# A change to a kernel

A Trainium2 kernel in Tile. Each change is traced through the code before it is run; then its result is given, and at the end why.

## The inputs

From the reference program:

~~~python
D_MODEL = 1024
BATCH = 1
SEQ = 256
DEPTH = 2
N_MIXERS = 2
N_A = (DEPTH + 1) // 2
N_B = DEPTH // 2
SSM_EXPAND = 2
D_INNER = SSM_EXPAND * D_MODEL
SSM_HEAD_DIM = 64
SSM_HEADS = D_INNER // SSM_HEAD_DIM
SSM_GROUPS = 8
SSM_HPG = SSM_HEADS // SSM_GROUPS
SSM_STATE = 128
CONV_K = 4
CONV_DIM = D_INNER + 2 * SSM_GROUPS * SSM_STATE
SSM_IN_DIM = D_INNER + CONV_DIM + SSM_HEADS
NORM_GROUP = D_INNER // SSM_GROUPS
CHUNK = 128
DT_MIN = 0.001
DT_MAX = 0.1
MLA_HEADS = 16
Q_LORA = 384
KV_LORA = 256
QK_NOPE = 64
QK_ROPE = 32
V_DIM = 64
QK_DIM = QK_NOPE + QK_ROPE
MLA_IN_DIM = Q_LORA + KV_LORA + QK_ROPE
ROPE_THETA = 10000.0
Q_BLOCK = 128
D_FF = 2816
EPS = 1e-6
N_A_LAYERS = DEPTH // 2
N_B_LAYERS = DEPTH - N_A_LAYERS
CONV_WIDTH = 3
N_HEADS = 8
HEAD_DIM = 64
ATT_WIDTH = N_HEADS * HEAD_DIM
RMS_EPS = 1e-6
_drawn_inputs = setup_inputs
def setup_inputs(seed=0):
    out = dict(first_inputs(seed))
    for name, value in second_inputs(seed + 1).items():
        if name != "x":
            out[name + "_2"] = value
    return out
def setup_inputs(seed=0):
    import zlib
    import numpy as np
    out = dict(_drawn_inputs(seed))
    spreads = {}
    factors = {'mla_q_a_norm': 7.234,
     'mla_kv_a_norm': 4.603,
     'mla_q_norm': 7.662,
     'mla_k_norm': 7.533,
     'norm_a_2': 3.686,
     'norm_kv_2': 8.0,
     'norm_b_2': 8.0,
     'norm_f_2': 2.858}
    for name, (base, spread) in spreads.items():
        noise = np.random.default_rng([zlib.crc32(name.encode()), seed]).standard_normal(out[name].shape)
        drawn = base * np.exp(spread * noise) if base else spread * noise
        out[name] = __import__('jax').numpy.asarray(drawn.astype(out[name].dtype))
    for name, factor in factors.items():
        out[name] = (out[name] * factor).astype(out[name].dtype)
    return out
~~~

## The kernel

This version passes the check below. Parts that the changes do not touch are left out, as marked.

~~~python
import math
from contextlib import ExitStack
import numpy as np
import concourse.bass as bass
import concourse.tile as tile
from concourse import mybir
F32 = mybir.dt.float32
F32R = mybir.dt.float32r
I32 = mybir.dt.int32
AF = mybir.ActivationFunctionType
ALU = mybir.AluOpType
PSUM = bass.MemoryType.PSUM
P = 128
T = 256
D = 1024
KD = D // P
DFF = 2816
# ... lines 18 to 23 stand in the diff
QL = 384
KVL = 256
ROPE = 32
QSCALE = 96 ** -0.5
# ... lines 28 to 38 stand in the diff
        at[name] = off
        off += n
    return at, off
VEC_SPEC = [
    ("norm_w", 48), ("norm_a", 8), ("norm_kv", 8), ("norm_b", 8), ("norm_f", 8),
    ("conv_w", 128), ("conv_b", 32), ("ssm_norm", 16), ("ssm_d", 16), ("conv_a", 24),
    ("q_a", 3), ("kv_a", 2), ("qn", 1), ("kn", 1), ("qr", 32), ("kr", 32),
    ("dt_bias", 32), ("a_log", 32), ("freq", 16),
]
# ... lines 48 to 54 stand in the diff
    expo = (np.arange(0, ROPE, 2, dtype=np.float32) / np.float32(ROPE)).astype(np.float64)
    return np.tile((1.0 / (10000.0 ** expo)).astype(np.float32), (P, 1))
def _trunc(v, bits):
    m, e = math.frexp(v)
    return math.ldexp(math.floor(m * 2 ** bits), e - bits)
TWO_PI = 2.0 * math.pi
PI2_1 = _trunc(TWO_PI, 13)
# ... lines 62 to 64 left out
class Pair:
    def __init__(self, hi, lo):
        self.hi, self.lo = hi, lo
    def __getitem__(self, idx):
        return Pair(self.hi[idx], self.lo[idx])
class Block:
    def __init__(self, nc, tc, ctx, a):
        self.nc, self.tc, self.a = nc, tc, a
        e = ctx.enter_context
        self.cp = e(tc.tile_pool(name="cp", bufs=1))
        self.sp = e(tc.tile_pool(name="sp", bufs=2))
        self.pp = e(tc.tile_pool(name="pp", bufs=2, space=PSUM))
        self.vec = self.cp.tile([P, NVEC], F32, name="vec")
        self.cst = self.cp.tile([P, NCST], F32R, name="cst")
# ... lines 79 to 81 left out
        self.split = {}
        self.n_load = self.n_prep = self.n_take = 0
        self.hooks = []
        self.ahead = SPLIT
    def act_t(self, name, cols=2 * T, dt=F32):
        return self.sp.tile([P, cols], dt, name=name, tag="act", bufs=28)
    def t1(self, name, cols=T, dt=F32):
        return self.sp.tile([P, cols], dt, name=name, tag="t1", bufs=6)
    def t2(self, name, cols=2 * T, dt=F32):
        return self.sp.tile([P, cols], dt, name=name, tag="t2", bufs=10)
# ... lines 92 to 98 stand in the diff
        return self.pp.tile([P, 512], F32, name=name, tag="acc", bufs=4)
    def dn(self, name):
        return self.pp.tile([P, 512], F32, name=name, tag="dn", bufs=2)
    def st(self, name):
        return self.pp.tile([P, 512], F32, name=name, tag="st", bufs=2)
    def v(self, name, i=0, n=1):
        o = VEC[name] + i
        return self.vec[:, o:o + n]
    def cr(self, name, i=0, n=P):
        o = CST[name] + i
        return self.cst[:, o:o + n]
    def c(self, name, i=0, n=P):
        return self.cr(name, i, n).bitcast(F32)
    def mm(self, out, lhsT, rhs, start=True, stop=True):
        self.nc.tensor.matmul(out, lhsT=lhsT, rhs=rhs, start=start, stop=stop)
    def mm3(self, out, a, b, start, stop):
        self.mm(out, a.hi, b.hi, start, False)
        self.mm(out, a.hi, b.lo, False, False)
        self.mm(out, a.lo, b.hi, False, stop)
    def halves(self, t, name, gain=None):
        nc = self.nc
        n = t.shape[-1]
        hi, lo = self.act_t(name + "h", n, F32R), self.act_t(name + "l", n, F32R)
        self.split_into(hi, lo, t, gain)
        return Pair(hi, lo)
    def split_into(self, hi, lo, t, gain=None):
        if gain is None:
            self.nc.scalar.activation(hi, t, AF.Copy)
            self.nc.vector.tensor_tensor(lo, t, hi.bitcast(F32), op=ALU.subtract)
            return
        self.nc.scalar.activation(hi, t, AF.Copy, scale=gain)
        self.stt(lo, t, gain, hi.bitcast(F32), ALU.mult, ALU.subtract)
    def mul(self, out, a, b):
        self.nc.vector.tensor_tensor(out, a, b, op=ALU.mult)
    def stt(self, out, a, s, b, op0, op1):
        self.nc.vector.scalar_tensor_tensor(out=out, in0=a, scalar=s, in1=b, op0=op0, op1=op1)
    def plan(self, key, src, kt, cols, rep=1):
        self.loads.append((key, src, kt, cols, rep))
    def load_next(self, step=8):
        for part in self.load_parts(step):
            part()
    def load_parts(self, step):
# ... lines 141 to 143 left out
        t = self.sp.tile([P, CHUNK], F32, name=f"w{self.n_load}", tag="raw", bufs=RAW)
# ... lines 145 to 148 left out
        def part(k):
            e = min(k + step, kt)
            self.nc.sync.dma_start(out=view[:, k:e], in_=srcv[:, k:e])
        return [lambda k=k: part(k) for k in range(0, kt, step)]
    def prep_next(self, step=1024):
        if self.n_prep < len(self.loads):
            for part in self.prep_parts(step):
                part()
            self.load_next()
    def prep_parts(self, step):
# ... lines 159 to 161 left out
        hi = self.sp.tile([P, CHUNK], F32R, name=f"h{i}", tag="whi", bufs=SPLIT)
        lo = self.sp.tile([P, CHUNK], F32R, name=f"l{i}", tag="wlo", bufs=SPLIT)
        n = kt * cols
        self.n_prep += 1
        def part(o):
            e = min(o + step, n)
            self.split_into(hi[:, o:e], lo[:, o:e], raw[:, o:e])
        def repeated():
            r4 = raw[:, :n].rearrange("p (k c) -> p k c", c=cols)[:, :, None, :].to_broadcast([P, kt, rep, cols])
            h4, l4 = (t[:, :n * rep].rearrange("p (k r c) -> p k r c", r=rep, k=kt) for t in (hi, lo))
            self.nc.scalar.activation(h4, r4, AF.Copy)
            self.nc.vector.tensor_tensor(l4, r4, h4.bitcast(F32), op=ALU.subtract)
        self.split[i] = Pair(*(t[:, :n * rep].rearrange("p (k c) -> p k c", k=kt) for t in (hi, lo)))
        return [lambda o=o: part(o) for o in range(0, n, step)] if rep == 1 else [repeated]
    def behind(self, instructions):
        stack = ExitStack()
        for i in instructions:
            stack.enter_context(self.tc.issue_after(i.ins))
        return stack
# ... lines 181 to 189 left out
        self.gains = gains
# ... lines 191 to 206 left out
    def norm_square(self, m, pool=False):
# ... lines 208 to 215 left out
        elif m == KD - 1 and not self.gains:
# ... lines 217 to 224 left out
    def col_stat(self, ps, sq):
        for c in range(2):
            self.mm(ps[:, c:c + 1], sq[:, c * P:(c + 1) * P], self.c("ones", 0, 1))
    def ms_of(self, ps, n, scale):
        ms = self.small("ms", n)
        self.nc.vector.tensor_scalar(ms, ps, scale, EPS, op0=ALU.mult, op1=ALU.add)
# ... lines 231 to 238 left out
    def spread(self, ps, r, cols=(0, 1)):
        for c in range(2):
            k = cols[c]
            self.nc.tensor.transpose(ps[:, c * P:(c + 1) * P], r[:, k:k + 1].to_broadcast([P, P]), self.c("ident"))
    def norm_spread(self):
        ps = self.st("bc")
        self.spread(ps, self.rt)
        self.rbc = self.sp.tile([P, T], F32, name="rbc", tag="rbc", bufs=2)
        self.nc.scalar.activation(self.rbc, ps[:, :T], AF.Copy)
# ... lines 248 to 252 left out
    def rb2(self, r):
        return r[:, None, :].to_broadcast([P, 2, T])
    def prologue(self):
        nc = self.nc
        self.halfs = self.cp.tile([P, 2], F32, name="halfs")
        nc.gpsimd.memset(self.halfs, -0.5)
        self.halfpi = self.cp.tile([P, 1], F32, name="halfpi")
# ... lines 260 to 262 left out
        for m, part in zip(range(0, KD, 2), self.load_parts(2)):
            t = self.cp.tile([P, 2 * T], F32, name=f"x{m}")
            nc.sync.dma_start(out=self.v2(t), in_=self.a["xT"][m * P:(m + 2) * P, :].rearrange("(k p) t -> p k t", p=P))
            part()
            self.x += [t[:, :T], t[:, T:]]
        for _ in range(RAW - 1):
            self.load_next()
        self.constants()
    def constants(self):
        nc = self.nc
        one, none, zero = self.t1("one"), self.t1("none"), self.t1("zero")
        for t, value in ((one, 1.0), (none, -1.0), (zero, 0.0)):
            nc.gpsimd.memset(t[:, :P], value)
        def keep(name, src, pattern, base, mult, op, fill=0.0, i=0, n=P):
            nc.gpsimd.affine_select(out=self.cr(name, i, n), in_=src[:, :n], pattern=pattern, base=base,
                                    channel_multiplier=mult, compare_op=op, fill=fill)
        col = [[-1, P]]
        row = [[1, P]]
        nc.gpsimd.tensor_copy(self.cr("ones"), one[:, :P])
        keep("ident", one, col, 0, 1, ALU.is_equal)
        keep("after", one, col, 0, 1, ALU.is_gt)
# ... lines 284 to 289 stand in the diff
                if name == "bias_a":
                    keep(name, zero, col, 0, 1, ALU.is_ge, NEG, i)
                else:
                    keep(name, zero, row, 0, -1, ALU.is_gt, NEG, i)
    def first_norm(self, gains):
        self.norm_start(gains)
        for m, part in zip(range(0, KD, 2), self.prep_parts(512)):
            self.norm_split(m)
            self.norm_split(m + 1)
            part()
        self.load_next()
        for m in range(KD):
            self.norm_square(m, m % 2 == 1)
        self.hooks = self.norm_hooks()
    def rope_tables(self):
# ... lines 305 to 310 left out
        self.mul(self.c2(ang), self.v("freq", 0, 16)[:, None, :].to_broadcast([P, 2, 16]),
                 pos[:, :, None].to_broadcast([P, 2, 16]))
# ... lines 313 to 315 left out
        def nearest(out, src, f):
            nc.vector.tensor_scalar(out, src, f, ROUND, op0=ALU.mult, op1=ALU.add)
            nc.vector.tensor_scalar(out, out, ROUND, None, op0=ALU.subtract)
        def less(kk, f):
            self.stt(ang, kk, -f, ang, ALU.mult, ALU.add)
        nearest(k, ang, 1.0 / TWO_PI)
        nearest(kh, k, 1.0 / 1024.0)
        self.stt(kl, kh, -1024.0, k, ALU.mult, ALU.add)
# ... lines 324 to 337 left out
        nc.scalar.activation(cos, ab, AF.Sin, scale=-1.0, bias=self.halfpi)
        self.rope_tab = {}
        for name in ("qr", "kr"):
            own, other = (self.cp.tile([P, 64], F32, name=name + n) for n in ("own", "other"))
            for h in range(2):
                def half(t, i):
                    return t.rearrange("p (c r) -> p c r", c=2)[:, :, i * 16:(i + 1) * 16]
                gain = self.v(name, h * 16, 16)[:, None, :].to_broadcast([P, 2, 16])
                self.mul(half(own, h), self.c2(cos), gain)
                self.stt(half(other, 1 - h), self.c2(sin), 1.0 if h == 0 else -1.0, gain, ALU.mult, ALU.mult)
            self.rope_tab[name] = (own, other)
        self.gqk = self.cp.tile([P, 1], F32, name="gqk")
        nc.gpsimd.memset(self.gqk, 1.0)
        self.mul(self.gqk[0:64], self.v("qn")[0:64], self.v("kn")[0:64])
    def c2(self, t):
        return t.rearrange("p (c f) -> p c f", c=2)
    def plan_out(self, key, src, nk, mc=2):
        for q in range(KD // mc):
            for k0 in range(0, nk, 8):
                n = min(8, nk - k0)
                self.plan((key, q, k0), src[k0 * P:(k0 + n) * P, q * mc * P:(q + 1) * mc * P], n, mc * P)
    def plan_ffn(self, i, j):
        a = self.a
        for c0 in range(0, DFF, 256):
            self.plan(("g", i, j, c0), a["ffn_w_gate"][i, j][:, c0:c0 + 256], KD, 256)
# ... lines 363 to 374 left out
    def ffn(self, i, j, gains, extra=None):
# ... lines 376 to 378 left out
        for pr in range(KF // 2):
            c0 = pr * 256
            pa, pb = self.acc("pg"), self.acc("pu")
# ... lines 382 to 391 left out
        for _ in self.project_out(("d", i, j), hid, KF, 0, gains, scale=0.5, by=self.rbc):
            pass
    def project_out(self, key, src, nk, late, gains, scale=1.0, by=None, mid=None, mc=2):
        self.norm_start(gains)
        chunks = range(0, nk, 8)
        for q in range(KD // mc):
            banks = [self.acc("po") for _ in range(mc)]
            order = list(range(nk))
            if q == 0 and late:
                w = {k0: self.take((key, q, k0)) for k0 in chunks}
                groups = [order[:nk - late], order[nk - late:]]
            else:
                w = {}
                groups = [order[k0:k0 + 8] for k0 in chunks]
            for ks in groups:
                if not w or ks[0] // 8 * 8 not in w:
                    w[ks[0] // 8 * 8] = self.take((key, q, ks[0] // 8 * 8))
                if mid and q == 0 and ks is groups[-1]:
                    mid()
                for m in range(mc):
                    for k in ks:
                        self.mm3(banks[m][:, :T], w[k // 8 * 8](k % 8, m * P, (m + 1) * P), src[k],
                                 k == order[0], k == order[-1])
            for i in range(mc):
                m = q * mc + i
                if by is None:
                    self.stt(self.x[m], banks[i][:, :T], scale, self.x[m], ALU.mult, ALU.add)
                else:
                    t = self.t1("res")
                    self.stt(t, banks[i][:, :T], scale, by, ALU.mult, ALU.mult)
                    self.nc.vector.tensor_tensor(self.x[m], t, self.x[m], op=ALU.add)
                self.norm_add(m)
                yield m
        self.hooks = self.norm_hooks()
    def plan_mamba(self):
        w = self.a["ssm_w_in"]
        self.plan("mdt", w[:, 6144:6176], KD, 32)
        for c0 in [4096 + i * 256 for i in range(8)] + [b + i * 256 for i in range(8) for b in (2048, 0)]:
            self.plan(("mi", c0), w[:, c0:c0 + 256], KD, 256)
        self.plan_out("mo", self.a["ssm_w_out"], 16)
    def mamba(self, gains):
        nc = self.nc
        xw = self.xw[0]
        ea = self.cp.tile([P, 32], F32, name="ea")
        nc.scalar.activation(ea, self.v("a_log", 0, 32), AF.Exp)
        wdt = self.take("mdt")
        pdt = self.dn("pdt")
        for k in range(KD):
            self.mm3(pdt[0:32, :T], wdt(k, 0, 32), xw[k], k == 0, k == KD - 1)
        self.run_hook()
        def dt_path():
            zt = self.t1("zt")
            nc.scalar.activation(zt[0:32, :], pdt[0:32, :T], AF.Copy)
            pdtt = self.dn("pdtt")
            for c in range(2):
                nc.tensor.transpose(pdtt[:, c * 32:(c + 1) * 32], zt[0:32, c * P:(c + 1) * P], self.c("ident")[0:32, 0:32])
            z = self.cp.tile([P, 64], F32, name="zdt")
            for c in range(2):
                self.stt(z[:, c * 32:(c + 1) * 32], pdtt[:, c * 32:(c + 1) * 32], self.rt[:, c:c + 1],
# ... lines 451 to 454 left out
            nc.scalar.activation(ex, ab, AF.Exp, scale=-1.0)
# ... lines 456 to 460 left out
            q2 = self.small("q2", 64)
            g.tensor_tensor(q2, q, q, op=ALU.mult)
            p = self.small("p", 64)
            g.tensor_scalar(p, q2, 1.0 / 17.0, None, op0=ALU.mult)
            for i in range(7, 0, -1):
                g.tensor_scalar(p, p, 1.0 / (2 * i + 1), None, op0=ALU.add)
                g.tensor_tensor(p, p, q2, op=ALU.mult)
# ... lines 468 to 470 left out
            dt = self.cp.tile([P, 64], F32, name="dt")
            g.tensor_scalar(p, p, 2.0, None, op0=ALU.mult)
            g.tensor_tensor(dt, p, z, op=ALU.add)
            dta = self.cp.tile([P, 64], F32, name="dta")
            nea = self.small("nea", 32)
            g.tensor_scalar(nea, ea, -1.0, None, op0=ALU.mult)
            for c in range(2):
                g.tensor_tensor(dta[:, c * 32:(c + 1) * 32], dt[:, c * 32:(c + 1) * 32], nea, op=ALU.mult)
            pe = self.dn("pe")
# ... lines 480 to 490 stand in the diff
            y = self.t1("yc")
            nc.scalar.activation(y, xr, AF.Identity, scale=self.v("conv_w", 3 * 32 + j), bias=self.v("conv_b", j))
            pool = POOLTAP(j)
            if pool:
                x3 = self.t1("x3")
                nc.gpsimd.tensor_tensor(x3, xr, self.v("conv_w", j).to_broadcast([P, T]), op=ALU.mult)
            for s in (1, 2) if pool else (1, 2, 3):
                self.stt(y[:, s:], xr[:, :T - s], self.v("conv_w", (3 - s) * 32 + j), y[:, s:], ALU.mult, ALU.add)
# ... lines 499 to 503 left out
        def b_tok(i):
            ps = self.st("pbt")
            for q in range(2):
                nc.tensor.transpose(ps[:, q * P:(q + 1) * P], bt[2 * i + q][:, :P], self.c("ident"))
            if i % 2 == 0:
                btok[i] = self.act_t("btok")
                btok[i + 1] = btok[i][:, T:]
            nc.scalar.activation(btok[i][:, :T], ps[:, :T], AF.Copy)
        def x_tok(g):
            ps = self.st("pxt")
            for c in range(2):
                for q in range(2):
                    nc.tensor.transpose(ps[:, (2 * c + q) * P:(2 * c + q + 1) * P],
# ... lines 517 to 522 stand in the diff
            self.pair_in(("mi", c0), ps, xw)
            after()
            both = self.act_t("xbc")
            for q in range(2):
                o = both[:, q * T:(q + 1) * T]
                conv_tile(ps[:, q * T:(q + 1) * T], (c0 - 2048) // P + q, o)
                (bt if 4096 <= c0 < 5120 else ct if c0 >= 5120 else xs).append(o)
        dt = dta = dte = None
        for i in range(8):
            conv_chunk(4096 + i * 256)
            if i == 0:
                dt, dta, dte = dt_path()
            if i > 3:
                b_tok(i - 4)
        yn = [None] * 16
        grp = [dict() for _ in range(SG)]
# ... lines 539 to 563 stand in the diff
            d = grp[g]
            ps = self.dn("pcb")
            for c in range(2):
                self.mm(ps[:, c * P:(c + 1) * P], bt[g][:, c * P:(c + 1) * P], ct[g][:, c * P:(c + 1) * P])
            cb = self.s1("cb")
# ... lines 569 to 578 stand in the diff
            nc.gpsimd.tensor_tensor(xe.rearrange("p (h d) -> p h d", d=64),
                                    xtok[g][0].rearrange("p (h d) -> p h d", d=64),
                                    dte[:, 4 * g:4 * g + 4, None].to_broadcast([P, 4, 64]), op=ALU.mult)
            d["xe"] = xe
        def state(g):
            d = grp[g]
            ps = self.st("pst")
            self.mm(ps[:, :T], btok[g // 2][:, (g % 2) * P:(g % 2 + 1) * P], d["xe"])
            d["state"] = self.s1("state")
            nc.scalar.activation(d["state"], ps[:, :T], AF.Copy)
        def outputs(g):
            d = grp[g]
            ps = (self.dn if g == SG - 1 else self.acc)("py")
            d["y"] = ps
            for u in range(2):
                for step in range(3):
                    for v in range(2):
# ... lines 596 to 599 left out
                        if step == 0:
                            self.mm(o[:, :P], xtok[g][0][:, hs], d["dec"][0][:, ls])
                        elif step == 1:
                            self.mm(o[:, P:], xtok[g][1][:, hs], d["dec"][1][:, ls], True, False)
                        else:
                            self.mm(o[:, P:], d["state"][:, hs], d["ce"][:, ls], False, True)
# ... lines 606 to 611 left out
        def gated(g):
# ... lines 613 to 616 left out
            for q in range(2):
                n = 2 * g + q
                self.stt(y[:, q * T:(q + 1) * T], xs[n], self.v("ssm_d", n), d["y"][:, q * T:(q + 1) * T],
                         ALU.mult, ALU.add)
            self.mul(y, y, d["z"])
# ... lines 622 to 629 left out
        def gspread(g):
# ... lines 631 to 634 left out
            for q in range(2):
                n = 2 * g + q
                self.stt(y[:, q * T:(q + 1) * T], y[:, q * T:(q + 1) * T], self.v("ssm_norm", n), ps[:, :T],
# ... lines 638 to 642 left out
        self.rbh = self.sp.tile([P, T], F32, name="rbh", tag="rbh", bufs=1)
        nc.vector.tensor_scalar(self.rbh, self.rbc, 0.5, None, op0=ALU.mult)
        def z_half(g, q, pz):
            if q == 0:
                self.wz = self.take(("mi", g * 256))
            for k in range(KD):
                self.mm3(pz[:, q * T:(q + 1) * T], self.wz(k, q * P, (q + 1) * P), xw[k], k == 0, k == KD - 1)
# ... lines 650 to 665 left out
            state(g)
            if g > 0:
                gspread(g - 1)
        outputs(SG - 1)
        gated(SG - 1)
        for _ in self.project_out("mo", yn, 16, 4, gains, mid=lambda: (gstat(SG - 1), gspread(SG - 1))):
            pass
# ... lines 673 to 679 stand in the diff
                self.plan("lq0", w[:, 0:256], KD, 256)
            if g == "R":
                self.plan("lq1", a["mla_w_q1"], KD, 160)
            if g == "A0":
                self.plan("lk", kv[:, 0:1024], 2, 1024)
            if g == "W":
                self.plan("lv", kv[:, 1024:2048], 2, 1024)
            if g[0] == "G":
                i = int(g[1])
                self.plan(("lq", i), a["mla_w_q_b"][:, i * 384:(i + 1) * 384], 3, 384)
        self.plan_out("lo", a["mla_w_out"], KD)
    def rsqrt_of(self, ms, n):
# ... lines 692 to 697 left out
        for i in range(3):
            b = self.small("nb", n)
            self.mul(b, y, y)
            self.stt(b, b, -0.5, ms, ALU.mult, ALU.mult)
            o = self.small("ny", n)
            self.stt(o, b, 1.5, y, ALU.add, ALU.mult)
            y = o
        return y
    def mla(self, gains):
        nc = self.nc
        xw = self.xw[0]
        def low(ps, gain):
            s = self.t1("csq")
# ... lines 711 to 713 left out
            self.split_into(p.hi, p.lo, ps, gain)
            return p, s
        def project_c():
            pa = self.acc("pckv")
            self.pair_in("lc", pa, xw)
            for q in range(2):
                ckv[q], sk[q] = low(pa[:, q * T:(q + 1) * T], self.v("kv_a", q))
        def project_q():
            pa = self.acc("pcq")
            self.pair_in("lq0", pa, xw)
            for q in range(2):
                cq[q], sq[q] = low(pa[:, q * T:(q + 1) * T], self.v("q_a", q))
        def project_r():
            w1 = self.take("lq1")
            pa = self.acc("pcqr")
            pkr = pa[0:32, T:]
            for o, c0, c1 in ((pa[:, :T], 0, P), (pkr, P, P + 32)):
                for k in range(KD):
                    self.mm3(o, w1(k, c0, c1), xw[k], k == 0, k == KD - 1)
            cq[2], sq[2] = low(pa[:, :T], self.v("q_a", 2))
            nc.scalar.activation(krf[0:32, :], pkr, AF.Copy)
        def tstat(tiles, scale):
# ... lines 736 to 740 left out
            self.stt(e, ps[:, 0:2], scale, em, ALU.mult, ALU.add)
# ... lines 742 to 745 left out
        krf = self.s1("krf")
        em, eek, eeq = (self.cp.tile([P, 2], F32, name=n) for n in ("em", "eek", "eeq"))
        rk = None
        def stat_x():
            times_eps(em, self.ms)
        def stat_c():
            nonlocal rk
# ... lines 753 to 755 left out
        def stat_q():
            times_eps(eeq, tstat(sq, 1.0 / QL))
        def heads(t, w):
            return t.rearrange("p (h d) -> p h d", d=w)
        def reduce(out, src):
            nc.vector.tensor_reduce(out, src, axis=mybir.AxisListType.X, op=ALU.add)
        def head_ms(out, s, w, e):
            self.stt(out, s, 1.0 / w, e[:, :, None].to_broadcast(list(s.shape)), ALU.mult, ALU.add)
        def rope(a, b, src, own, other):
            a3, b3 = heads(a, 32), heads(b, 32)
            g = nc.gpsimd
            g.tensor_tensor(a3, src, own, op=ALU.mult)
            for h in range(2):
                o, i = (slice(k * 16, (k + 1) * 16) for k in (h, 1 - h))
                g.tensor_tensor(b3[:, :, o], src[:, :, i], other[:, :, o], op=ALU.mult)
            g.tensor_tensor(a, a, b, op=ALU.add)
            return a3
        def tab(name, c):
            return [t[:, None, c * 32:(c + 1) * 32].to_broadcast([P, 4, 32]) for t in self.rope_tab[name]]
        k1 = [[None] * 2 for _ in range(2)]
        ks = self.small("ks", 34)
        ks3 = self.c2(ks)
        wk = kr = rks = None
        def k_half(half):
            nonlocal wk
            if wk is None:
                wk = self.take("lk")
            for c in range(2):
# ... lines 784 to 788 left out
                k1[c][half] = self.act_t("k1")
                nc.scalar.activation(k1[c][half], ps, AF.Copy)
                reduce(ks3[:, c, half * 8:(half + 1) * 8], heads(s, 64))
        def k_rope():
            nonlocal kr
            pt = self.st("pkrt")
            for i in range(2):
                nc.tensor.transpose(pt[:, i * 32:(i + 1) * 32], krf[0:32, i * P:(i + 1) * P],
                                    self.c("ident")[0:32, 0:32])
            krt, krq = self.small("krt", 64), self.small("krq", 64)
            nc.scalar.activation(krq, pt[:, 0:64], AF.Square)
            nc.scalar.activation(krt, pt[:, 0:64], AF.Copy)
            reduce(ks3[:, :, 16], heads(krq, 32))
            kr = rope(self.small("ra", 64), self.small("rb", 64), heads(krt, 32),
                      *(heads(t, 32) for t in self.rope_tab["kr"]))
        def k_norm():
            nonlocal rks
            head_ms(ks3[:, :, 0:16], ks3[:, :, 0:16], 64, eek)
            head_ms(ks3[:, :, 16:17], ks3[:, :, 16:17], 32, em)
            rks = self.c2(self.rsqrt_of(ks, 34))
        kk = [[None] * 4 for _ in range(2)]
        def make_k(i):
# ... lines 811 to 818 stand in the diff
        qr = [[None] * 4 for _ in range(2)]
        qs = [None] * 2
        def q_group(i):
            w = self.take(("lq", i))
            if i % 2 == 0:
                qs[i // 2] = self.small("qs", 32)
            s3 = qs[i // 2].rearrange("p (c g h) -> p c g h", c=2, g=2)
            for c in range(2):
                ps = self.acc("pq")
                for k in range(3):
                    self.mm3(ps[:, 0:384], cq[k][:, c * P:(c + 1) * P], w(k, 0, 384), k == 0, k == 2)
                qq[c][i] = self.act_t("qq")
                nc.scalar.activation(qq[c][i][:, 0:384], ps[:, 0:384], AF.Copy)
                s = self.t2("qsq", 384)
                nc.scalar.activation(s, ps[:, 0:384], AF.Square)
                reduce(s3[:, c, i % 2, 0:4], heads(s, 96)[:, :, 0:64])
                reduce(s3[:, c, i % 2, 4:8], heads(s, 96)[:, :, 64:96])
                b = self.sp.tile([P, P], F32, name="rb", tag="rb", bufs=2)
                qr[c][i] = rope(qq[c][i][:, 384:512], b, heads(qq[c][i][:, 0:384], 96)[:, :, 64:96], *tab("qr", c))
        def q_norm(b):
            s4 = qs[b].rearrange("p (g h) -> p g h", g=4)
            e4 = self.small("e4", 4)
            nc.vector.tensor_copy(self.c2(e4), eeq[:, :, None].to_broadcast([P, 2, 2]))
            head_ms(s4[:, :, 0:4], s4[:, :, 0:4], 64, e4)
            head_ms(s4[:, :, 4:8], s4[:, :, 4:8], 32, e4)
            r = self.rsqrt_of(qs[b], 32).rearrange("p (c g h) -> p c g h", c=2, g=2)
            for g in range(2):
                for c in range(2):
                    q3 = heads(qq[c][2 * b + g][:, 0:384], 96)
                    self.mul(q3[:, :, 0:64], q3[:, :, 0:64], r[:, c, g, 0:4, None].to_broadcast([P, 4, 64]))
                    self.mul(q3[:, :, 64:96], qr[c][2 * b + g], r[:, c, g, 4:8, None].to_broadcast([P, 4, 32]))
        kT, qT = [None] * 8, [None] * 8
        def turn(src, n):
            ps = self.st("ptr")
            for v in range(2):
                h = 2 * n + v
                for c in range(2):
                    nc.tensor.transpose(ps[0:96, (2 * v + c) * P:(2 * v + c + 1) * P],
                                        src[c][h // 4][:, (h % 4) * 96:(h % 4 + 1) * 96], self.c("ident"))
            return ps[0:96]
        def k_turn(n):
            ps = turn(kk, n)
            kT[n] = self.act_t("kT")
            nc.scalar.activation(kT[n][0:96], ps, AF.Copy, scale=self.gqk[0:96])
        def q_turn(n):
            ps = turn(qq, n)
            qT[n] = self.act_t("qT")
            nc.vector.tensor_copy(qT[n][0:96], ps)
        vt = [[None] * 2 for _ in range(2)]
        def v_part(c):
            for half in range(2):
# ... lines 870 to 872 left out
                vt[c][half] = self.act_t("v")
                nc.scalar.activation(vt[c][half], ps, AF.Copy, scale=rk[:, c:c + 1])
        def get_v():
            nonlocal wv
            wv = self.take("lv")
        wv = None
# ... lines 879 to 889 stand in the diff
            d = hd[h]
            n, b = h // 2, (h % 2) * T
            ps = self.acc("ps")
            self.mm(ps[:, 0:384], self.cr("ident"), self.cr("bias_a", 0, 384), True, False)
            for i in range(2):
                o = ps[:, i * P:(2 * i + 1) * P]
                self.mm(o, qT[n][0:96, b + i * P:b + (i + 1) * P], kT[n][0:96, b:b + (i + 1) * P], False, i == 1)
            mx = self.small("mx", 2)
            nc.vector.reduce_max(mx[:, 0:1], ps[:, 0:P], axis=mybir.AxisListType.X)
            nc.vector.reduce_max(mx[:, 1:2], ps[:, P:3 * P], axis=mybir.AxisListType.X)
            nc.vector.tensor_scalar(mx, mx, -QSCALE, None, op0=ALU.mult)
            e = self.t2("pe", 384)
            sm = self.small("sm", 2)
            nc.scalar.activation(e[:, 0:P], ps[:, 0:P], AF.Exp, scale=QSCALE, bias=mx[:, 0:1], accum_out=sm[:, 0:1])
# ... lines 904 to 911 stand in the diff
            pt = self.dn("ppt")
            for b, src in ((0, 0), (1, 1), (2, 2)):
                nc.tensor.transpose(pt[:, b * P:(b + 1) * P], d["p"][:, src * P:(src + 1) * P], self.c("ident"))
            t = self.t2("pT", 384)
            nc.scalar.activation(t, pt[:, :384], AF.Copy)
            d["pT"] = t
        def att_pv(n):
            po = self.st("po")
            for step in range(2):
                for v in range(2):
                    h = 2 * n + v
                    pT = hd[h]["pT"]
                    vh = vt[step][h // 8][:, (h % 8) * 64:(h % 8 + 1) * 64]
                    if step == 0:
                        self.mm(po[v * 64:(v + 1) * 64, 0:T], vh, pT[:, 0:T], True, False)
                    else:
                        self.mm(po[v * 64:(v + 1) * 64, P:T], vh, pT[:, T:3 * P], False, True)
            t = self.act_t("oT", dt=F32R)
# ... lines 930 to 958 stand in the diff
        for j in range(4):
            for q in (1, 2, 3, 0):
                c0 = q * D + j * 256
                self.plan(("ca", j, q), a["w_in_a"][:, c0:c0 + 256], KD, 256)
        self.plan_out("co", a["w_out_a"], KD)
    def conv_mixer(self, gains):
# ... lines 965 to 968 left out
        for j in range(4):
            pc, px, pg, pb = (self.acc(n) for n in ("pc", "px", "pg", "pb"))
            self.pair_in(("ca", j, 1), pc, xw)
            if r2 is None:
                r2 = self.sp.tile([P, T], F32, name="r2", tag="rbh", bufs=1)
                self.mul(r2, self.rbc, self.rbc)
# ... lines 975 to 978 left out
            self.mul(vv, px, cs)
            y = self.t2("yv")
            for q in range(2):
                m = 2 * j + q
                yq, vq = y[:, q * T:(q + 1) * T], vv[:, q * T:(q + 1) * T]
                nc.scalar.activation(yq, vq, AF.Copy, scale=self.v("conv_a", 16 + m))
                for s in (1, 2):
                    self.stt(yq[:, s:], vq[:, :T - s], self.v("conv_a", (2 - s) * 8 + m), yq[:, s:], ALU.mult, ALU.add)
# ... lines 987 to 990 left out
            self.mul(y, y, g1)
            self.pair_in(("ca", j, 0), pb, xw)
            o = self.t2("cm")
            self.mul(o, pb, y)
            p = self.halves(o, "cm")
            outs += [p[:, 0:T], p[:, T:2 * T]]
        for _ in self.project_out("co", outs, KD, 2, gains, by=self.rbc):
            pass
    def plan_stick(self):
        a = self.a
        for j in range(2):
            self.plan(("sk", j), a["w_kv"][:, j * 256:(j + 1) * 256], KD, 256)
        for j in range(2):
            self.plan(("sq", j), a["w_in_b"][:, j * 256:(j + 1) * 256], KD, 256)
        for j in range(2):
            self.plan(("sv", j), a["w_kv"][:, 512 + j * 256:512 + (j + 1) * 256], KD, 256)
        for j in range(2):
            self.plan(("sg", j), a["w_in_b"][:, 512 + j * 256:512 + (j + 1) * 256], KD, 256)
        self.plan_out("so", a["w_out_b"], 4, 4)
    def stick(self):
# ... lines 1011 to 1022 left out
        re = self.sp.tile([P, T], F32, name="re", tag="rbh", bufs=1)
# ... lines 1024 to 1026 left out
        hd = [dict() for _ in range(8)]
        def z_products(h, ps):
            n, b = h // 2, (h % 2) * 64
            self.mm(ps[:, 0:384], self.cr("ident"), self.cr("bias_b", 0, 384), True, False)
            self.mm(ps[:, 0:T], kT[n][b:b + 64, 0:P], qT[n][b:b + 64, :], False, False)
# ... lines 1032 to 1078 left out
        def v_part(j):
# ... lines 1080 to 1206 left out
~~~

## The check

Each version is built for the chip and then run in the instruction-level simulator with its race detector on. The run must end, and the outputs must be finite and agree with the reference within bounds. A version can fail by a data race, a semaphore race, a deadlock, NaN or inf, wrong values, a read of memory that it has not written, or a refusal by the build. The simulator fills memory that was never written with NaN and refuses most reads of bytes that still belong to an earlier tile. Tile gives a tile its slot at its first write; tiles of one tag take their slots in the order in which the code first writes them, while other ready work may be reordered; a deadlock over slots is found when the kernel is built.

## Change 1, to the kernel above

~~~diff
--- before.py
+++ after.py
@@ -18,6 +18,7 @@
 KF = DFF // P
 EPS = 1e-6
 NEG = -1e30
+BIG = 1e30
 DI = 2048
 SG = 8
 NH = 16
@@ -28,11 +29,11 @@
 RAW = 3
 SPLIT = 3
 CHUNK = 2048
-LAG = 2
 POOLTAP = lambda j: j < 28 and j % 2 == 0
-SEQ = "Q x R C e G0 r G1 c A0 A1 N0 n W V0 K0 K1 k0 V1 K2 K3 k1 G2 q0 q1 k2 k3"
-Q_AT = {2: 3}
-PREP_AT = (9, 11, 13)
+MLA_ORDER = "Q p x R p C e p G0 p r G1 p c A0 A1 N0 p n W p V0 K0 K1 k0 V1 K2 K3 k1 G2 p q0 q1 k2 k3 S q2 S k4 S q3 S G3 N1 k5 T S q4 T S p k6 T S q5 T S k7 T S q6 T S T S q7 T S p T S T S p T S T S T"
+PREP_STEP = 512
+POOL_P = (1, 3, 5, 7, 9, 11, 13, 15)
+POOL_K = ()
 def _columns(spec):
     at, off = {}, 0
     for name, n in spec:
@@ -48,7 +49,7 @@
 VEC, NVEC = _columns(VEC_SPEC)
 CST_SPEC = [
     ("ident", 128), ("after", 128), ("upto", 128), ("ones", 128), ("nones", 128), ("ntri", 128),
-    ("bias_a", 384), ("bias_b", 384),
+    ("bias_a", 384), ("bias_b", 384), ("head", 32),
 ]
 CST, NCST = _columns(CST_SPEC)
 def _rope_rates():
@@ -92,7 +93,7 @@
     def s1(self, name):
         return self.sp.tile([P, T], F32, name=name, tag="s1", bufs=3)
     def s2(self, name, dt=F32):
-        return self.sp.tile([P, 2 * T], dt, name=name, tag="s2", bufs=4)
+        return self.sp.tile([P, 2 * T], dt, name=name, tag="s2", bufs=3)
     def small(self, name, cols, dt=F32):
         return self.sp.tile([P, cols], dt, name=name, tag="small", bufs=12)
     def acc(self, name):
@@ -284,6 +285,10 @@
         keep("upto", one, row, 0, -1, ALU.is_ge)
         nc.gpsimd.tensor_copy(self.cr("nones"), none[:, :P])
         keep("ntri", none, col, 0, 1, ALU.is_ge)
+        nc.gpsimd.tensor_copy(self.cr("head", 0, 32), zero[:, 0:32])
+        for i in range(4):
+            nc.gpsimd.affine_select(out=self.cr("head", 0, 32), in_=self.c("head", 0, 32), pattern=[[-1, 32]],
+                                    base=-32 * i, channel_multiplier=1, compare_op=ALU.not_equal, fill=1.0)
         for name in ("bias_a", "bias_b"):
             nc.gpsimd.tensor_copy(self.cr(name, P, P), zero[:, :P])
             for i in (0, 2 * P):
@@ -480,11 +485,21 @@
             self.mm(pe[:, 0:32], self.c("after"), dta[:, 0:32])
             dte = self.cp.tile([P, 32], F32, name="dte")
             nc.scalar.activation(dte, pe[:, 0:32], AF.Exp)
-            self.mul(dte, dte, dt[:, 0:32])
-            dth = self.cp.tile([P, 64], F32R, name="dth")
-            dtl = self.cp.tile([P, 64], F32R, name="dtl")
-            self.split_into(dth, dtl, dta)
-            return dt, (dth.bitcast(F32), dtl.bitcast(F32)), dte
+            pa = self.dn("pa")
+            for c in range(2):
+                r4 = self.t1("r4")[:, :P]
+                g.tensor_copy(r4.rearrange("p (n h) -> p n h", n=4),
+                              dta[:, None, c * 32:(c + 1) * 32].to_broadcast([P, 4, 32]))
+                self.mm(pa[:, c * P:(c + 1) * P], r4, self.c("upto"))
+            own, other = (self.cp.tile([P, T], F32R, name=n) for n in ("own", "other"))
+            one = self.c("ones")[:, 0:1].to_broadcast([P, T])
+            nc.scalar.activation(own[0:64], pa[0:64, :T], AF.Copy, scale=-1.0)
+            self.stt(own[32:64], pa[32:64, :T], -1.0, own[32:64].bitcast(F32), ALU.mult, ALU.subtract)
+            nc.scalar.activation(own[64:128], one[64:128], AF.Copy)
+            nc.scalar.activation(other[64:128], pa[64:128, :T], AF.Copy)
+            nc.vector.tensor_tensor(other[96:128], pa[96:128, :T], other[96:128].bitcast(F32), op=ALU.subtract)
+            nc.scalar.activation(other[0:64], one[0:64], AF.Copy)
+            return dt, (own, other), dte
         def conv_tile(ps, j, o):
             xr = self.t1("xr")
             self.mul(xr, ps, self.rbc)
@@ -517,6 +532,9 @@
                                         xs[2 * g + q][:, c * P:(c + 1) * P], self.c("ident"))
             both = self.t2("xtok")
             nc.scalar.activation(both, ps, AF.Copy)
+            x4 = both.rearrange("p (c h d) -> p c h d", c=2, d=64)
+            d4 = dt.rearrange("p (c h) -> p c h", c=2)[:, :, 4 * g:4 * g + 4, None].to_broadcast([P, 2, 4, 64])
+            nc.gpsimd.tensor_tensor(x4, x4, d4, op=ALU.mult)
             xtok[g] = [both[:, :T], both[:, T:]]
         def conv_chunk(c0, after=lambda: None):
             ps = self.acc("pin")
@@ -539,25 +557,22 @@
         def seg(g):
             d = grp[g]
             d["dec"] = []
-            ud = [[], []]
-            for c in range(2):
-                for part in dta:
-                    u = self.s2("ud", F32R)
-                    nc.gpsimd.tensor_tensor(
-                        u.rearrange("p (r l) -> p r l", r=4),
-                        self.c("upto")[:, None, :].to_broadcast([P, 4, P]),
-                        part[:, c * 32 + 4 * g:c * 32 + 4 * g + 4, None].to_broadcast([P, 4, P]), op=ALU.mult)
-                    ud[c].append(u)
+            ud = []
+            for c in range(2):
+                u = self.s2("ud", F32R)
+                nc.gpsimd.tensor_tensor(
+                    u.rearrange("p (r l) -> p r l", r=4),
+                    dta[1].bitcast(F32)[:, None, c * P:(c + 1) * P].to_broadcast([P, 4, P]),
+                    self.c("head", 4 * g, 4)[:, :, None].to_broadcast([P, 4, P]), op=ALU.mult)
+                ud.append(u)
             for c in range(2):
                 ps = self.dn("pseg")
-                for i in range(2):
-                    self.mm(ps, self.cr("after"), ud[c][i], i == 0, i == 1)
+                self.mm(ps, dta[0][:, c * P:(c + 1) * P], ud[c])
                 e = self.t2("dec")
                 nc.scalar.activation(e, ps, AF.Exp)
                 d["dec"].append(e)
             ps = self.dn("pacs")
-            for i in range(2):
-                self.mm(ps, self.cr("ones"), ud[1][i], i == 0, i == 1)
+            self.mm(ps, self.cr("ones")[64:128], ud[1][64:128])
             d["ce"] = self.t2("ce")
             nc.scalar.activation(d["ce"], ps, AF.Exp)
         def scores(g):
@@ -569,10 +584,8 @@
             self.mul(cb.rearrange("p (c l) -> p c l", c=2), ps[:, :T].rearrange("p (c l) -> p c l", c=2),
                      self.c("upto")[:, None, :].to_broadcast([P, 2, P]))
             for c in range(2):
-                for r in range(4):
-                    e = d["dec"][c][:, r * P:(r + 1) * P]
-                    h = c * 32 + 4 * g + r
-                    self.stt(e, e, dt[:, h:h + 1], cb[:, c * P:(c + 1) * P], ALU.mult, ALU.mult)
+                e = d["dec"][c].rearrange("p (r l) -> p r l", r=4)
+                self.stt(e, e, BIG, cb[:, None, c * P:(c + 1) * P].to_broadcast([P, 4, P]), ALU.min, ALU.mult)
             e = d["ce"].rearrange("p (r l) -> p r l", r=4)
             nc.gpsimd.tensor_tensor(e, e, ct[g][:, None, P:2 * P].to_broadcast([P, 4, P]), op=ALU.mult)
             xe = self.s1("xe")
@@ -673,7 +686,7 @@
     def plan_mla(self):
         a = self.a
         w, kv = a["mla_w_in"], a["mla_w_kv_b"]
-        for g in SEQ.split() + [f"G{g}" for g in Q_AT.values()]:
+        for g in MLA_ORDER.split():
             if g == "C":
                 self.plan("lc", w[:, 384:640], KD, 256)
             if g == "Q":
@@ -811,8 +824,9 @@
             for c in range(2):
                 kk[c][i] = self.act_t("kk")
                 k3 = heads(kk[c][i][:, 0:384], 96)
-                self.mul(k3[:, :, 0:64], heads(k1[c][i // 2][:, (i % 2) * T:(i % 2 + 1) * T], 64),
-                         rks[:, c, 4 * i:4 * i + 4, None].to_broadcast([P, 4, 64]))
+                (nc.gpsimd if i in POOL_K else nc.vector).tensor_tensor(
+                    k3[:, :, 0:64], heads(k1[c][i // 2][:, (i % 2) * T:(i % 2 + 1) * T], 64),
+                    rks[:, c, 4 * i:4 * i + 4, None].to_broadcast([P, 4, 64]), op=ALU.mult)
                 nc.gpsimd.tensor_tensor(k3[:, :, 64:96], kr[:, c:c + 1, :].to_broadcast([P, 4, 32]),
                                         rks[:, c, 16:17, None].to_broadcast([P, 4, 32]), op=ALU.mult)
         qq = [[None] * 4 for _ in range(2)]
@@ -879,11 +893,6 @@
         parts = {"C": project_c, "Q": project_q, "R": project_r, "x": stat_x, "c": stat_c, "e": stat_q, "r": k_rope,
                  "n": k_norm, "W": get_v}
         units = {"A": k_half, "K": make_k, "G": q_group, "N": q_norm, "V": v_part, "k": k_turn, "q": q_turn}
-        for step in SEQ.split():
-            if len(step) == 1:
-                parts[step]()
-            else:
-                units[step[0]](int(step[1]))
         oT = [None] * 8
         hd = [dict() for _ in range(NH)]
         def att_scores(h):
@@ -904,8 +913,14 @@
             d["ins"] = [nc.scalar.activation(e[:, P:3 * P], ps[:, P:3 * P], AF.Exp, scale=QSCALE, bias=mx[:, 1:2],
                                              accum_out=sm[:, 1:2])]
             nc.vector.reciprocal(sm, sm)
-            nc.vector.tensor_scalar(e[:, 0:P], e[:, 0:P], sm[:, 0:1], None, op0=ALU.mult)
-            d["ins"].append(nc.vector.tensor_scalar(e[:, P:3 * P], e[:, P:3 * P], sm[:, 1:2], None, op0=ALU.mult))
+            for i in range(2):
+                o = e[:, i * P:(2 * i + 1) * P]
+                if h in POOL_P:
+                    nc.gpsimd.tensor_tensor(o, o, sm[:, i:i + 1].to_broadcast([P, (i + 1) * P]), op=ALU.mult)
+                else:
+                    n = nc.vector.tensor_scalar(o, o, sm[:, i:i + 1], None, op0=ALU.mult)
+            if h not in POOL_P:
+                d["ins"].append(n)
             d["p"] = e
         def att_trans(h):
             d = hd[h]
@@ -930,29 +945,35 @@
             oT[n] = Pair(t[:, :T], t[:, T:])
             self.split_into(oT[n].hi, oT[n].lo, po[:, :T])
             hd[2 * n] = hd[2 * n + 1] = None
-        for h in range(NH):
-            n = h // 2
-            att_scores(h)
-            if h in PREP_AT:
-                with self.behind(hd[h]["ins"]):
-                    self.prep_next()
-            if h in Q_AT:
-                q_group(Q_AT[h])
-                if Q_AT[h] == 3:
-                    q_norm(1)
-            if h % 2 == 0 and n + 2 < 8:
-                q_turn(n + 2)
-            if h % 2 == 1 and n + 4 < 8:
-                k_turn(n + 4)
-            if h >= LAG:
-                att_trans(h - LAG)
-                if (h - LAG) % 2 == 1:
-                    att_pv((h - LAG) // 2)
+        scored = turned = 0
+        def score():
+            nonlocal scored
+            att_scores(scored)
+            scored += 1
+        def finish_head():
+            nonlocal turned
+            att_trans(turned)
+            if turned % 2:
+                att_pv(turned // 2)
+            turned += 1
+        def prep():
+            with self.behind(hd[scored - 1]["ins"] if scored else []):
+                self.prep_next(PREP_STEP)
+        parts = {"C": project_c, "Q": project_q, "R": project_r, "x": stat_x, "c": stat_c, "e": stat_q, "r": k_rope,
+                 "n": k_norm, "W": get_v, "S": score, "T": finish_head, "p": prep}
+        units = {"A": k_half, "K": make_k, "G": q_group, "N": q_norm, "V": v_part, "k": k_turn, "q": q_turn}
+        self.ahead = 1
+        for step in MLA_ORDER.split():
+            if len(step) == 1:
+                parts[step]()
+            else:
+                units[step[0]](int(step[1]))
+        self.ahead = SPLIT
+        late = KD - turned // 2
         def rest():
-            for h in range(NH - LAG, NH):
-                att_trans(h)
-            att_pv(7)
-        for _ in self.project_out("lo", oT, KD, 1, gains, mid=rest):
+            while turned < NH:
+                finish_head()
+        for _ in self.project_out("lo", oT, KD, late, gains, mid=rest):
             pass
     def plan_conv(self):
         a = self.a
~~~

### Trace

1. Hunks, in order.
- BIG=1e30 is added. SEQ, LAG, Q_AT and PREP_AT give way to MLA_ORDER, PREP_STEP, POOL_P and an empty POOL_K.
- CST gains `("head", 32)` at its end, and tag `s2` goes from 4 to 3 slots.
- `constants` fills `head` on GpSimd.
- `dt_path` drops dt from `dte` and replaces dth/dtl by `own`/`other` [P,256] F32R, through a `dn` bank `pa` and two `t1` tiles.
- `x_tok` multiplies `both` by dt. `seg` builds two `ud` instead of four, with one matmul per chunk. `scores` uses one stt per chunk with min BIG.
- `plan_mla` iterates MLA_ORDER, and `make_k` has an engine choice.
- `att_scores` scales odd heads on GpSimd. The MLA loop is driven by S, T and p tokens, and `late` is computed.

2. `head`. zeros are copied in, then for i in 0..3 `affine_select` with base -32i, multiplier 1, pattern [[-1,32]] and `not_equal` fills 1.0 where p - 32i - j == 0. Thus head[p,j]=1 exactly when p%32==j. The source `zero[:, 0:32]` lies inside the memset `t[:, :P]`. The in-place passes are partition-local, so each Q7 core reads only its own 16 partitions.

3. `pa`. `r4` holds dta for chunk c four times over the columns, all 128 of them written by the copy. `upto` is 1 where l - p >= 0. So pa[32n+h, cP+l] is the running sum acs of head h. Both matmuls start and stop at once in disjoint columns of one bank; PSUM's bit clearing by the second cannot hurt the first, because nothing accumulates. `dn` has two banks: pdt, pdtt and pe are each consumed by code printed or ordered ahead of `pa`'s reuse.

4. `own` and `other`. own[0:64] = hi(-acs); own[32:64] becomes -acs minus that hi, the low part; own[64:128] = 1. other[64:128] = hi(acs), rows 96..127 become the low part, other[0:64] = 1. All 128 rows of each are written. Starts are 0, 32, 64 and 96 with spans 64, 32, 64 and 32. Each Vector instruction has one PSUM and one SBUF input, in the same quadrant, so the PSUM input limit and the quadrant hazard are not met. All writers output F32R, as the split tiles do. PSUM is read by ACT and DVE only; GpSimd reads SBUF `dta`.

5. `seg`, g=0, c=0: u[p,r,l] = other[p,l] * head[p,r]. For column (r,l) the matmul gives own(hi)+own(lo) of -acs[s] and other hi+lo of acs[l], that is acs[l]-acs[s]. For l>=s this equals the old `after` x `ud` sum over s<k<=l. At g=7 the head columns are 28..31, inside 32. `pacs` contracts rows 64..127 of `ud[1]` against ones: acs of chunk 1 at l, the same value as before. Both operands start at partition 64, with K=64. Out is 512 fp32, one bank.

6. Question: what of l<s? There acs[l]-acs[s] is positive. With decay summed over as many as 127 tokens, Exp may overflow to inf; the old code gave 1 there. `self.stt(e, e, BIG, cb..., ALU.min, ALU.mult)` clamps inf to 1e30, and cb was multiplied by `upto`, hence 0 for l<s; 1e30*0=0. No inf-inf arises, since `ps` is finite. Valid entries are at most about 1 and pass the min. The check speaks of finite outputs, and the inf does not leave `dec`. What remains is whether an intermediate inf alone is objected to; no printed line shows that.

7. Where dt went. Formerly dec carried dt[s] and dte carried dt. Now `x4 * d4` scales xtok at token s, head 4g+h. Layout of `both` is (2c+q)*128, so (c h d) with h=4, d=64 matches; d4 steps c by 32. Consumers: outputs steps 0 and 1 use xtok with dec, `xe` uses xtok times dte. Each receives dt once. The D term reads `xs`, unscaled, which is right. `dt` is rebound by the i==0 trip of the first loop. The x_tok calls are left out, but an x_tok needs xs, and chunks below 4096 come only after all eight B/C chunks; dt is set. The three free dims match those of `repeated`.

8. Precision: hi+lo keeps acs nearly to fp32, and subtracting values of a few hundred leaves errors around 1e-5 in the exponent. Harmless.

9. Space and `s2`: own/other cost 2048 B against 512 for dth/dtl, head 128 B, and s2 saves 2048 B, a net fall. Each `seg` now needs two `ud` in three slots, against four in four. Other `s2` users, if any, are in left-out lines. `own` and `other` names differ from `qrown` and `krown`, so there is no tag sharing.

10. Weight order. Planned by MLA_ORDER: lq0, lq1, lc, G0, G1, lk, lv, G2, G3. Taken: Q, R, C, G0, G1, A0, W, G2, G3. Equal. S, T, p, k and q tokens plan nothing.

11. Counting tokens: four S before the first T; then T1 S5 q4, T2 S6 p k6, T3 S7 q5, T4 S8 k7, T5 S9 q6, T6 S10, T7 S11 q7, T8 S12 p, T9 S13, T10 S14 p, T11 S15, T12 S16, T13. So 16 S and 13 T. Head 4 (S5) needs q2 and k2: both earlier. Head 8 (S9) needs q4, after N1, and k4. Head 12 (S13) needs q6 and k6; head 14 (S15) needs q7 and k7. All are earlier. q3 precedes G3, but reads qq group 1, normalised by N0.

12. `late = 8 - 13//2 = 2`. Groups are k 0..5 and 6..7; oT[0..5] are set by T2..T12. `rest` runs heads 13, 14, 15, giving pv(6) and pv(7) before the last group, since `mid` precedes it. Every src[k] exists.

13. `hd[scored - 1]` at p: 5, 11 and 13, with turned 2, 8 and 10, so never None. With scored 0 the list is empty. For odd heads "ins" holds the activation alone, a legal list. The rebinding of `n` in att_scores comes after its last use.

14. Slots. `t2`: four or five live `pe`, at most two or three pT, and qsq within ten. `act`: at G3 about kk 4, qq 4, vt 4, kT 5, qT 4, no more than the old order, since q3 now frees group 1 of qq first.

15. Split slots: is there a deadlock with three `whi`/`wlo`? Eight p follow the takes through G2, one each; three more come after G3 for the `lo` pieces. The body of `take` is left out. An extra prep would wait for a slot freed by `project_out`, while S and T work, which does not depend on it, stays ready; `behind` only puts prep after scored heads. No cycle is visible.

16. Odd-head scaling: e and sm are SBUF, `o` is [P,128] then [P,256] with matching broadcast, reciprocal earlier. att_trans reads `d["p"]` through tracked tiles, so Tile orders the GpSimd write before the transpose.

17. Weighing: no certain fault was found. The riskiest new access is the read of overflowing `dec` in `scores`, closed by `ALU.min` with BIG against the masked cb; then the prep slots. The forecast is a pass, with intermediate inf as the main remainder.

Verdict before the run: it passes the check (chance of passing: 77 in 100).

### Result

The version produced NaN or inf.

~~~text
NonfiniteError: dt.float32@pseg_3249_set:[[512, 128], [1, 512]]_acted has 3320 nonfinite elements, 5.06591796875%
~~~

## Trying a fix

Step 6 found the overflow and left its intermediate inf open. The message counts 3320 of 128 × 512 = 65536 elements, 5.0659 percent, in the Exp of `pseg`, before `ALU.min` in `scores`. The exponent itself must be capped at 0, which leaves l>=s unchanged up to rounding.

~~~diff
--- before.py
+++ after.py
@@ -570,5 +570,6 @@
                 self.mm(ps, dta[0][:, c * P:(c + 1) * P], ud[c])
                 e = self.t2("dec")
-                nc.scalar.activation(e, ps, AF.Exp)
+                nc.vector.tensor_scalar(e, ps, 0.0, None, op0=ALU.min)
+                nc.scalar.activation(e, e, AF.Exp)
                 d["dec"].append(e)
             ps = self.dn("pacs")
~~~

With exponents at most 0, Exp gives at most 1, and the masked `cb` still zeroes l<s. The cap reads one PSUM bank on Vector and writes the same `dec` tile that Exp then overwrites, so no tile is added and the order of first writes stays. The later `ALU.min` is harmless. The remaining risk is a fault in the new MLA order, which the stop in `seg` could have hidden; the slots were accepted by the build. Chance of passing: 85 in 100.

The patched version passed the check.

The run confirms that a cap before Exp clears the message and that the rest, the new MLA order included, passes the check; it was not run on a chip. The patch cures the fault for the check and keeps the change, at the price of one more Vector instruction for each chunk of each group ahead of Exp. `ALU.min` with `BIG` in `scores` is now redundant. The cap did not have to be 0, as the try has it: by the code any cap from 0 to a little below 88.7 keeps Exp finite and leaves l>=s as it is up to rounding (not run).

## Why change 1 failed

The deciding rule comes from the message: a nonfinite result of an activation fails, and the check lists "NaN or inf" without confining it to outputs. Before the change, `after` times `upto` x dta left an empty sum for l < s, so Exp gave 1. A chip is likely unharmed (not run): by the code `ALU.min` with `BIG`, then a zero `cb`, turns a +inf into 0.

On a chip. Only the checker objects to this; by the code and the pages no harm to the result on a chip follows (not run).

The trace in hindsight. Step 6 reached the right place and weighed it wrongly. It wrote that no printed line shows an objection to an intermediate inf, though the check lists "NaN or inf" as a failure apart from the outputs. It relied on "The check speaks of finite outputs, and the inf does not leave `dec`", and let a later clamp answer for an earlier write.

Step 8 speaks of "values of a few hundred". If that is so, differences across a chunk can readily pass 88.7, about where Exp leaves fp32, which makes overflow probable where step 6 only says that Exp may overflow; the two steps were never set against each other. Step 17 then ranked the overflow as closed by `ALU.min`, kept the intermediate inf only as a remainder, and forecast a pass.

The counts of steps 11 to 13 hold on recount, and the patched version's run bears out the pass that the trace expected of the MLA order and the prep slots.

To carry over. When a masked difference of running sums replaces a masked sum before Exp, work out the exponent on the masked side; a clamp or mask placed after the activation does not stop a check on intermediates.
